# A change to a kernel

A Trainium2 kernel in Tile for eight cores. Each change is traced through the code before it is run; then its result is given, and at the end why.

## The inputs

From the reference program:

~~~python
D_MODEL = 1024
BATCH = 1
SEQ = 512
DEPTH = 1
D_MIX = D_MODEL
D_ATTN = D_MIX // 2
D_POOL = D_MIX - D_ATTN
HEAD_DIM = 64
ATTN_HEADS = D_ATTN // HEAD_DIM
DILATED_PATTERNS = ((128, 1), (512, 4), (2048, 16))
WBLK = 128
POOL_WINDOWS = (2, 4, 8, 16)
N_POOL_GROUPS = len(POOL_WINDOWS)
POOL_GROUP_DIM = D_POOL // N_POOL_GROUPS
PEER_HEADS = 8
N_KEYS = 128
N_EXPERTS = N_KEYS * N_KEYS
PEER_TOPK = 16
PEER_QDIM = 256
PEER_HALF = PEER_QDIM // 2
TOKEN_CHUNK = 128
EPS = 1e-6
NEG = -1e30
kernel_name = "hymba_dilated_pool_peer_block"
_drawn_inputs = setup_float32
def setup_float32(seed: int = 0) -> dict:
    key = jax.random.key(0)
    ks = jax.random.split(key, 13)
    f32 = jnp.float32
    x = jax.random.normal(ks[0], (BATCH, SEQ, D_MODEL), f32)
    norm_mix = 1.0 + 0.1 * jax.random.normal(ks[1], (DEPTH, D_MODEL), f32)
    w_in = jax.random.normal(ks[2], (DEPTH, D_MODEL, 3 * D_ATTN + D_POOL), f32) * D_MODEL ** -0.5
    w_pool = jax.random.normal(ks[3], (DEPTH, N_POOL_GROUPS, POOL_GROUP_DIM, POOL_GROUP_DIM), f32) * POOL_GROUP_DIM ** -0.5
    pool_scale = 1.0 + 0.1 * jax.random.normal(ks[4], (DEPTH, D_POOL), f32)
    w_out = jax.random.normal(ks[5], (DEPTH, D_MIX, D_MODEL), f32) * D_MIX ** -0.5
    norm_ffn = 1.0 + 0.1 * jax.random.normal(ks[6], (DEPTH, D_MODEL), f32)
    w_query = jax.random.normal(ks[7], (DEPTH, D_MODEL, PEER_HEADS * PEER_QDIM), f32) * D_MODEL ** -0.5
    sub_keys = jax.random.normal(ks[8], (DEPTH, PEER_HEADS, 2, N_KEYS, PEER_HALF), f32) * PEER_HALF ** -0.5
    expert_u = jax.random.normal(ks[9], (DEPTH, N_EXPERTS, D_MODEL), f32) * D_MODEL ** -0.5
    expert_v = jax.random.normal(ks[10], (DEPTH, N_EXPERTS, D_MODEL), f32) * PEER_TOPK ** -0.5
    norm_final = 1.0 + 0.1 * jax.random.normal(ks[11], (D_MODEL,), f32)
    return {"x": x, "norm_mix": norm_mix, "w_in": w_in, "w_pool": w_pool, "pool_scale": pool_scale,
            "w_out": w_out, "norm_ffn": norm_ffn, "w_query": w_query, "sub_keys": sub_keys,
            "expert_u": expert_u, "expert_v": expert_v, "norm_final": norm_final}
def setup_float32(seed=0):
    import zlib
    import numpy as np
    out = dict(_drawn_inputs(seed))
    spreads = {}
    factors = {}
    for name, (base, spread) in spreads.items():
        noise = np.random.default_rng([zlib.crc32(name.encode()), seed]).standard_normal(out[name].shape)
        drawn = base * np.exp(spread * noise) if base else spread * noise
        out[name] = __import__('jax').numpy.asarray(drawn.astype(out[name].dtype))
    for name, factor in factors.items():
        out[name] = (out[name] * factor).astype(out[name].dtype)
    return out
def setup_inputs():
    return {k: jnp.asarray(v).astype(jnp.bfloat16) for k, v in setup_float32(0).items()}
~~~

## The kernel

This version passes the check below.

~~~python
import numpy as np
import ml_dtypes
from concourse import mybir, bass
BF = mybir.dt.bfloat16
F32 = mybir.dt.float32
I32 = mybir.dt.int32
ALU = mybir.AluOpType
ACTF = mybir.ActivationFunctionType
RSQRT = ACTF.Abs_reciprocal_sqrt
AX = mybir.AxisListType
ALL = ("core_a", "core_b", "hbm")
NEG = -1e30
EPS = 1e-6
bf = ml_dtypes.bfloat16
def input_shard_spec():
    return {
        "expert_u": (None, ALL, None),
        "expert_v": (None, ALL, None),
        "w_query": (None, None, ALL),
        "sub_keys": (None, ALL, None, None, None),
    }
def _consts():
    q = np.arange(128)[:, None]
    k = np.arange(128)[None, :]
    def lnc(off):
        d = q - k + 128 * off
        c = ((d >= 0) & (d <= 128)).astype(int) + ((d >= 0) & (d % 4 == 0)) + ((d >= 0) & (d % 16 == 0))
        m = np.where(c > 0, np.log(np.maximum(c, 1)), NEG).astype(np.float32)
        hi = m.astype(bf)
        lo = np.where(c > 0, m - hi.astype(np.float32), 0.0).astype(bf)
        return hi, lo
    m0, m1, m2 = lnc(0), lnc(1), lnc(2)
    mask = np.concatenate([np.concatenate([m2[x], m2[x], m1[x], m0[x]], 1) for x in range(2)], 1)
    ident = np.eye(128, dtype=np.float32).astype(bf)
    p = np.arange(128)
    sel = (p[:, None] % 16 == np.arange(16)[None, :]).astype(np.float32)
    pat = np.concatenate([(p[:, None] // 8) == (p[None, :] // 8), (p[:, None] // 4) == (p[None, 0:64] // 4)], 1) / 1024.0
    code = np.broadcast_to(np.array([a * 16 + b for a, b in _cand()], np.float32), (128, 50))
    cb = np.concatenate([mask.astype(bf), sel.astype(bf), pat.astype(bf), code.astype(bf)], 1)
    bands = np.zeros((8, 128, 272), np.float32)
    inv = np.zeros((8, 64, 129), np.float32)
    for c in range(8):
        w = (2, 4, 8, 16)[c // 2]
        s = np.arange(128)[:, None]
        t = np.arange(128)[None, :]
        band = ((t - s >= 0) & (t - s < w)).astype(np.float32)
        eye = np.eye(128)
        bands[c, :, 0:128] = band - eye * np.minimum(t + 1, w)
        bands[c, :, 128:256] = band - eye * w
        bands[c, :, 256:272] = (t + 128 - s < w)[:, 0:16]
        inv[c, :, 0:128] = 1.0 / np.minimum(np.arange(128) + 1, w)
        inv[c, :, 128] = 1.0 / w
    return ident, cb, bands.astype(bf), inv
def _cand():
    out = [(0, b) for b in range(16)]
    out += [(a, 0) for a in range(1, 16)]
    out += [(1, b) for b in range(1, 8)]
    out += [(2, b) for b in range(1, 5)]
    out += [(3, b) for b in range(1, 4)]
    out += [(4, b) for b in range(1, 3)]
    out += [(a, 1) for a in range(5, 8)]
    return out
def kernel(tc, ins, outs):
    nc = tc.nc
    V, S, P, T = nc.vector, nc.scalar, nc.gpsimd, nc.tensor
    G8 = [list(range(8))]
    id_n, cb_n, bands_n, inv_n = _consts()
    id_d = nc.inline_tensor(id_n, name="c_id")
    cb_d = nc.inline_tensor(cb_n, name="c_bf")
    bands_d = nc.inline_tensor(bands_n, name="c_band")
    inv_d = nc.inline_tensor(inv_n, name="c_inv")
    SYNC = mybir.DependencyInfo(mybir.DependencyClass.Sync, mybir.DependencyReason.DATA)
    stream = []
    def paced(depth, **kw):
        d = nc.sync.dma_start(**kw)
        if len(stream) >= depth:
            tc.add_manual_dep(d.ins, stream[-depth].ins.name, SYNC, reason="pace the weight stream")
        stream.append(d)
        return d
    ET = mybir.EngineType
    with tc.sbuf_pool(name="sb", bufs=1) as sb, tc.psum_pool(name="ps", bufs=1) as ps, \
            tc.manual_schedule(engines={ET.PE, ET.Activation, ET.DVE, ET.Pool, ET.SP}):
        def bank(dt, n, name, tag="b", bufs=5):
            return ps.tile([128, n], dt, name=name, tag=tag, bufs=bufs)
        def after(d, instr):
            tc.add_manual_dep(d.ins, instr.ins.name, SYNC, reason="hold the weight stream")
        x = sb.tile([128, 4, 1024], BF, name="x", tag="t8", bufs=3)
        xv = ins["x"][0].rearrange("(a p) d -> p a d", p=128)
        ident_t = sb.tile([128, 128], BF, name="ident")
        ident = ident_t[:]
        vec = sb.tile([20, 128], BF, name="vec")
        nc.sync.dma_start(out=x[:, 0, :], in_=xv[:, 0, :])
        nc.sync.dma_start(out=ident, in_=id_d[:, :])
        nc.sync.dma_start(out=x[:, 1, :], in_=xv[:, 1, :])
        nc.sync.dma_start(out=vec[0:8], in_=ins["norm_mix"][0].rearrange("(a p) -> a p", p=128))
        for a in (2, 3):
            nc.sync.dma_start(out=x[:, a, :], in_=xv[:, a, :])
        pid = nc.sync.partition_id()
        win = sb.tile([128, 8, 4, 64], BF, name="win", tag="s4")
        wv = ins["w_in"][0].rearrange("(a p) (k c) -> p a k c", p=128, k=4)
        for k in range(4):
            nc.sync.dma_start(out=win[:, :, k, :], in_=wv[:, :, k, bass.ds(pid * 64, 64)])
        cb = sb.tile([128, 1024 + 16 + 192 + 50], BF, name="cb")
        nc.sync.dma_start(out=cb[:], in_=cb_d[:, :])
        bands = sb.tile([128, 272], BF, name="bands", tag="bands", bufs=1)
        inv = sb.tile([128, 129], F32, name="inv", tag="inv", bufs=1)
        xo = sb.tile([64, 1024], BF, name="xo", tag="s2", bufs=4)
        epst = sb.tile([128, 1], F32, name="epst")
        V.memset(epst[:], EPS)
        dummy = sb.tile([128, 1], F32, name="dummy")
        def preload(func):
            S.activation(out=dummy[:], in_=epst[:], func=func)
        preload(RSQRT)
        wrm = sb.tile([128, 512], BF, name="wrm")
        V.memset(wrm[:], 0.0)
        def stir(n):
            pw = bank(F32, 512, "pw")
            for _ in range(n):
                T.matmul(pw[:], wrm[:, 0:128], wrm[:], start=True, stop=True)
        stir(5)
        onesf_t = sb.tile([128, 128], F32, name="onesf")
        V.memset(onesf_t[:], 1.0)
        onesf = onesf_t[:]
        onesb_t = sb.tile([128, 128], BF, name="onesb")
        V.memset(onesb_t[:], 1.0)
        onesb = onesb_t[:]
        qsc = sb.tile([128, 1], F32, name="qsc")
        V.memset(qsc[0:64], 0.125)
        V.memset(qsc[64:128], 1.0)
        kz = sb.tile([128, 512], BF, name="kz", tag="kz", bufs=1)
        V.memset(kz[64:128], 0.0)
        woa, wop = [], []
        wa = []
        for g in range(4):
            w = sb.tile([128, 2, 1024], BF, name="w4", tag="w4", bufs=8)
            if g < 3:
                P.memset(w[64:128], 0.0)
            wa.append(w)
            woa += [w[:, 0, :], w[:, 1, :]]
        wpool = sb.tile([128, 4, 2, 128], BF, name="wpool", tag="wpool", bufs=1)
        P.memset(wpool[0:64], 0.0)
        smalls = [(vec[8:16], ins["norm_ffn"][0].rearrange("(a p) -> a p", p=128)),
                  (vec[16:20], ins["pool_scale"][0].rearrange("(a p) -> a p", p=128)),
                  (bands[:], bands_d[bass.ds(pid, 1), :, :].rearrange("o p f -> (o p) f")),
                  (inv[64:128], inv_d[bass.ds(pid, 1), :, :].rearrange("o p f -> (o p) f"))]
        xov = ins["x"][0].rearrange("(t r j) d -> r t j d", t=4, r=8)
        for t in range(4):
            smalls.append((xo[t * 16:(t + 1) * 16, :], xov[bass.ds(pid, 1), t].rearrange("o j d -> (o j) d")))
        big = [(wa[g][0:64], ins["w_out"][0, g * 128:(g + 1) * 128].rearrange("(r p) d -> p r d", p=64)) for g in range(4)]
        big.append((wpool[64:128], ins["w_pool"][0].rearrange("g (h p) d -> p g h d", h=2)))
        for g in range(2):
            w = sb.tile([128, 2, 1024], BF, name="w4", tag="w4", bufs=8)
            for h in range(2):
                big.append((w[:, h], ins["w_out"][0, 512 + g * 256 + h * 128:640 + g * 256 + h * 128]))
            wop += [w[:, 0, :], w[:, 1, :]]
        for n, (o, i) in enumerate(big):
            paced(3, out=o, in_=i)
            if n < len(smalls):
                nc.sync.dma_start(out=smalls[n][0], in_=smalls[n][1])
        mask = cb[:, 0:1024]
        vecT = sb.tile([128, 20], BF, name="vecT")
        gmix, gffn, pscale = vecT[:, 0:8], vecT[:, 8:16], vecT[:, 16:20]
        ss = sb.tile([128, 4], F32, name="ss")
        rstd = sb.tile([128, 4], F32, name="rstd")
        xT = sb.tile([128, 8, 512], BF, name="xT", tag="t8", bufs=3)
        winb = sb.tile([128, 8, 256], BF, name="winb", tag="g4", bufs=4)
        def fold(E, k):
            E.tensor_tensor(winb[:, :, k * 64:(k + 1) * 64], win[:, :, k, :],
                            gmix.unsqueeze(2).to_broadcast([128, 8, 64]), op=ALU.mult)
        def root(a0, a1):
            S.activation(out=rstd[:, a0:a1], in_=ss[:, a0:a1], func=RSQRT, scale=1.0 / 1024, bias=epst[:])
        for a in range(4):
            pt = ps.tile([128, 8, 128], BF, name="pt", tag="t", bufs=2)
            for k in range(8):
                T.transpose(pt[:, k, :], x[:, a, k * 128:(k + 1) * 128], ident)
            V.tensor_copy(xT[:, :, a * 128:(a + 1) * 128], pt[:])
            sq = sb.tile([128, 1024], BF, name="sq", tag="s2", bufs=4)
            S.activation(out=sq[:], in_=x[:, a, :], func=ACTF.Square, accum_out=ss[:, a:a + 1])
            if a == 0:
                pvec = ps.tile([128, 20], BF, name="pvec", tag="f", bufs=1)
                T.transpose(pvec[:, 0:8], vec[0:8], ident[0:8, 0:8])
                V.tensor_copy(gmix, pvec[:, 0:8])
            if a == 2:
                root(0, 3)
        root(3, 4)
        dg = sb.tile([128, 4, 128], F32, name="dg", tag="s2", bufs=4)
        prb = ps.tile([128, 512], F32, name="prb", tag="f", bufs=1)
        def rowscale(a0, a1):
            for a in range(a0, a1):
                S.mul(dg[:, a, :], ident, rstd[:, a:a + 1])
                T.matmul(prb[:, a * 128:(a + 1) * 128], onesf, dg[:, a, :], start=True, stop=True)
        fold(P, 1)
        fold(V, 0)
        fold(P, 3)
        fold(V, 2)
        P.memset(wa[3][64:128], 0.0)
        stir(2)
        rowscale(0, 4)
        pqk = bank(F32, 512, "pqk")
        for k in range(8):
            T.matmul(pqk[:], winb[:, k, 0:128], xT[:, k, :], start=(k == 0), stop=(k == 7))
        qT = sb.tile([128, 512], BF, name="qT", tag="qT", bufs=1)
        rb = sb.tile([128, 512], F32, name="rb", tag="s2", bufs=4)
        S.copy(rb[:], prb[:])
        preload(ACTF.Exp)
        V.scalar_tensor_tensor(kz[0:64], pqk[64:128, :], 1.0, rb[64:128, :], op0=ALU.mult, op1=ALU.mult)
        for c in (slice(384, 512), slice(0, 384)):
            V.scalar_tensor_tensor(qT[:, c], pqk[:, c], qsc[:], rb[:, c], op0=ALU.mult, op1=ALU.mult)
        ORD = (3, 2, 1, 0)
        psc, mx, den, pe, pn, ptp, pT = [[None] * 4 for _ in range(7)]
        prob = sb.tile([128, 8, 512], BF, name="prob", tag="t8", bufs=3)
        def masks(a):
            n = (a + 1) * 128
            psc[a] = bank(F32, 512, "psc")
            T.matmul(psc[a][:, 0:n], ident, mask[:, 512 - n:512], start=True, stop=False)
            T.matmul(psc[a][:, 0:n], ident, mask[:, 1024 - n:1024], start=False, stop=False)
        def score(a):
            n = (a + 1) * 128
            T.matmul(psc[a][:, 0:n], qT[:, a * 128:(a + 1) * 128], kz[:, 0:n], start=False, stop=True)
        def peak(a):
            n = (a + 1) * 128
            mx[a] = sb.tile([128, 1], F32, name="mx", bufs=4)
            V.tensor_reduce(mx[a][:], psc[a][:, 0:n], axis=AX.X, op=ALU.max, negate=True)
            pe[a] = prob[:, a]
            den[a] = sb.tile([128, 1], F32, name="den", bufs=4)
            S.activation(out=pe[a][:, 0:n], in_=psc[a][:, 0:n], func=ACTF.Exp, bias=mx[a][:], accum_out=den[a][:])
        msend = sb.tile([128, 8, 4, 16], BF, name="msend")
        po = [None] * 4
        sends = []
        def norm(a):
            n = (a + 1) * 128
            pn[a] = prob[:, 4 + a]
            V.reciprocal(den[a][:], den[a][:])
            d = V.tensor_scalar(pn[a][:, 0:n], pe[a][:, 0:n], den[a][:], None, op0=ALU.mult)
            ptp[a] = ps.tile([128, 4, 128], BF, name="ptp", tag="t", bufs=2)
            for b in range(a + 1):
                T.transpose(ptp[a][:, b, :], pn[a][:, b * 128:(b + 1) * 128], ident)
            return d
        def flip(a):
            pT[a] = prob[:, a].rearrange("p (b q) -> p b q", b=4)
            V.tensor_copy(pT[a][:, 0:a + 1, :], ptp[a][:, 0:a + 1, :])
        def windows():
            pwin = ps.tile([128, 4, 128], F32, name="pwin", tag="f", bufs=1)
            T.matmul(pwin[:, 0, :], vz[:, 0, :], bands[:, 0:128], start=True, stop=True)
            for a in range(1, 4):
                T.matmul(pwin[:, a, :], vz[:, a, :], bands[:, 128:256], start=True, stop=False)
                T.matmul(pwin[:, a, 0:16], vz[:, a - 1, :], bands[:, 256:272], start=False, stop=True)
            S.mul(msend[64:128, :, 1:4, :].rearrange("p s a j -> p a s j"),
                  pwin[64:128, 1:4, :].rearrange("p a (s j) -> p a s j", j=16), inv[64:128, 128:129])
            return pwin
        def window0(pwin):
            sends.append(V.tensor_tensor(msend[64:128, :, 0, :], pwin[64:128, 0, :].rearrange("p (s j) -> p s j", j=16),
                                         inv[64:128, 0:128].rearrange("p (s j) -> p s j", j=16), op=ALU.mult))
        def attend(a):
            if a % 2:
                po[a] = bank(F32, 256, "po")
            p_ = po[a | 1][:, a % 2 * 128:a % 2 * 128 + 128]
            for b in range(a + 1):
                T.matmul(p_, vz[:, b, :], pT[a][:, b, :], start=(b == 0), stop=(b == a))
            if a % 2 == 0:
                sends.append(S.copy(msend[0:64, :, a:a + 2, :].rearrange("p s a j -> p a s j"),
                                    po[a | 1][0:64, :].rearrange("p (a s j) -> p a s j", a=2, j=16)))
        vz = sb.tile([128, 4, 128], BF, name="vz")
        pvz = [ps.tile([128, 2, 128], F32, name="pvz", tag="f", bufs=1), None]
        def values(a):
            for k in range(8):
                T.matmul(pvz[a // 2][:, a % 2, :], xT[:, k, a * 128:(a + 1) * 128], winb[:, k, 128:256],
                         start=(k == 0), stop=(k == 7))
        def scale_values(a):
            S.mul(vz[:, a, :], pvz[a // 2][:, a % 2, :], rstd[:, a:a + 1])
        for a in ORD:
            masks(a)
        pvz[1] = ps.tile([128, 2, 128], F32, name="pvz2", tag="b", bufs=5)
        score(3)
        peak(3)
        score(2)
        peak(2)
        values(0)
        values(1)
        scale_values(0)
        scale_values(1)
        score(1)
        score(0)
        values(2)
        values(3)
        norm(3)
        peak(1)
        norm(2)
        scale_values(2)
        scale_values(3)
        peak(0)
        flip(3)
        pwin = windows()
        attend(3)
        norm(1)
        flip(2)
        attend(2)
        norm(0)
        flip(1)
        window0(pwin)
        attend(1)
        flip(0)
        attend(0)
        uv = ins["expert_u"][0].rearrange("(a p) c -> p a c", p=128)
        vv = ins["expert_v"][0].rearrange("(a p) c -> p a c", p=128)
        un = []
        def load_u(g, dep=None):
            u = sb.tile([128, 2, 1024], BF, name="un", tag="un", bufs=3)
            d = paced(2, out=u[:], in_=uv[:, 2 * g:2 * g + 2, :])
            if dep is not None:
                after(d, dep)
            un.append(u)
        u = sb.tile([128, 2, 1024], BF, name="un", tag="un", bufs=3)
        paced(4, out=u[:], in_=uv[:, 0:2, :])
        un.append(u)
        keys = sb.tile([128, 2, 128], BF, name="keys")
        paced(4, out=keys[:], in_=ins["sub_keys"][0, 0].rearrange("p k c -> k p c"))
        wq = sb.tile([128, 8, 256], BF, name="wq")
        wqv = ins["w_query"][0].rearrange("(a p) c -> p a c", p=128)
        paced(3, out=wq[:, 0:4], in_=wqv[:, 0:4])
        after(paced(3, out=wq[:, 4:8], in_=wqv[:, 4:8]), sends[-1])
        load_u(1)
        u34 = sb.tile([128, 4, 1024], BF, name="u34", tag="t8", bufs=3)
        ud = []
        def load_ud(g, u=None, dep=None):
            if u is None:
                u = sb.tile([128, 2, 1024], BF, name="ud", tag="un", bufs=3)[:]
            for q in range(4):
                kw = dict(out=u[32 * q:32 * q + 32].rearrange("p a (e c) -> p (a e) c", e=4),
                          in_=ins["expert_u"][0][g * 256:(g + 1) * 256, q * 256:(q + 1) * 256].rearrange("(a p) c -> p a c", p=32))
                if q == 0:
                    d = paced(2, **kw)
                    if dep is not None:
                        after(d, dep)
                else:
                    d = nc.sync.dma_start(**kw)
                    if q == 3:
                        stream[-1] = d
            ud.append(u)
        load_ud(2)
        load_ud(3, u34[:, 0:2, :])
        keyc_t = sb.tile([128, 128], I32, name="keyc")
        P.iota(keyc_t[:], pattern=[[1, 128]], base=0, channel_multiplier=0)
        keyc = keyc_t[:]
        code_t = sb.tile([128, 50], I32, name="code")
        P.tensor_copy(code_t[:], cb[:, 1232:1282])
        code = code_t[:]
        pat_t = sb.tile([128, 192], F32, name="pat")
        P.tensor_copy(pat_t[:], cb[:, 1040:1232])
        pat = [pat_t[:, 0:128], pat_t[0:64, 128:192]]
        sel_t = sb.tile([128, 4, 16, 4], BF, name="sel")
        P.memset(sel_t[:], 0.0)
        for kk in range(4):
            P.tensor_copy(sel_t[:, kk, :, kk], cb[:, 1024:1040])
        sel = sel_t[:].rearrange("p a j k -> p a (j k)")
        identf = sb.tile([128, 128], F32, name="identf")
        P.tensor_copy(identf[:], ident)
        mrecv = sb.tile([128, 8, 64], BF, name="mrecv")
        hall = [sb.tile([128, 8, 4, 64], BF, name=f"hall{h}") for h in range(2)]
        lrecv = sb.tile([128, 192], BF, name="lrecv")
        gx = [sb.tile([128, 8, 16, 16], BF, name=f"gx{t}") for t in range(4)]
        yrecv = [sb.tile([128, 8, 128], BF, name=f"yr{t}") for t in range(3)]
        ylast = [sb.tile([128, 512], BF, name=f"yl{h}") for h in range(2)]
        frecv = [sb.tile([128, 8, 128], BF, name=f"fr{t}") for t in range(3)]
        frecv.append(sb.tile([64, 8, 256], BF, name="fr3"))
        shared = [mrecv[:], hall[0][:], hall[1][:], lrecv[:]] + [g[:] for g in gx] + [y[:] for y in yrecv + ylast] + [f[:] for f in frecv]
        with tc.collective(replica_groups=G8, shared_outs=shared, sems=17) as cc:
            cc.remote_dma_broadcast_einops(mrecv[:], msend[:].rearrange("p s t j -> p s (t j)"),
                                           remote_sem=cc.sems[0], rearrange="R p S f -> S p R f")
            cc.wait_inc(cc.sems[0], 16, acquire=[mrecv[:]])
            iotab = sb.tile([128, 128, 16], BF, name="iotab")
            P.iota(iotab[:], pattern=[[1, 128], [0, 16]], base=0, channel_multiplier=0, allow_small_or_imprecise_dtypes=True)
            iota16 = sb.tile([128, 16, 16], BF, name="iota16")
            P.iota(iota16[:], pattern=[[1, 16], [0, 16]], base=0, channel_multiplier=0, allow_small_or_imprecise_dtypes=True)
            uT = sb.tile([128, 16, 8, 128], BF, name="uT")
            def prep_u(e, E):
                pu = ps.tile([128, 8, 128], BF, name="pu", tag="t", bufs=2)
                for k in range(8):
                    T.transpose(pu[:, k, :], un[e // 2][:, e % 2, k * 128:(k + 1) * 128], ident)
                if E is V:
                    V.tensor_copy(uT[:, e], pu[:])
                else:
                    S.copy(uT[:, e], pu[:])
            pv2 = ps.tile([128, 20], BF, name="pv2", tag="f", bufs=1)
            T.transpose(pv2[:], vec[:], ident[0:20, 0:20])
            V.tensor_copy(vecT[:, 8:20], pv2[:, 8:20])
            pxo = ps.tile([128, 8, 64], BF, name="pxo", tag="t", bufs=2)
            for k in range(8):
                T.transpose(pxo[:, k, :], xo[:, k * 128:(k + 1) * 128], ident[0:64, 0:64])
            xoT = sb.tile([128, 8, 64], BF, name="xoT")
            V.tensor_copy(xoT[:], pxo[:])
            preload(RSQRT)
            stir(1)
            prep_u(0, S)
            prep_u(1, S)
            pmx = bank(F32, 256, "pmx")
            for g in range(4):
                for h in range(2):
                    T.matmul(pmx[:, g * 64:(g + 1) * 64], wpool[:, g, h, :], mrecv[:, 2 * g + h, :],
                             start=(h == 0), stop=(h == 1))
            mixT = sb.tile([128, 4, 64], BF, name="mixT")
            V.tensor_tensor(mixT[:], pmx[:].rearrange("p (g t) -> p g t", g=4),
                            pscale.unsqueeze(2).to_broadcast([128, 4, 64]), op=ALU.mult)
            x2T = sb.tile([128, 8, 64], F32, name="x2T")
            sqT = sb.tile([128, 8, 64], BF, name="sqT")
            x2g = sb.tile([128, 8, 64], F32, name="x2g", tag="s2", bufs=4)
            for k0, k1 in ((0, 4), (4, 7), (7, 8)):
                px2 = bank(F32, 64 * (k1 - k0), "px2")
                for k in range(k0, k1):
                    o = px2[:, (k - k0) * 64:(k - k0 + 1) * 64]
                    kd = k * 128
                    for r in range(8):
                        T.matmul(o, woa[r][:, kd:kd + 128], mrecv[:, r, :], start=(r == 0), stop=False)
                    for g in range(4):
                        T.matmul(o, wop[g][:, kd:kd + 128], mixT[:, g, :], start=False, stop=(g == 3))
                ks = slice(k0, k1)
                V.tensor_tensor(x2T[:, ks], px2[:].rearrange("p (k t) -> p k t", k=k1 - k0), xoT[:, ks], op=ALU.add)
                S.activation(out=sqT[:, ks], in_=x2T[:, ks], func=ACTF.Square)
                V.tensor_tensor(x2g[:, ks], x2T[:, ks], gffn[:, ks].unsqueeze(2).to_broadcast([128, k1 - k0, 64]), op=ALU.mult)
            pss = bank(F32, 64, "pss")
            for k in range(8):
                T.matmul(pss[:], onesb, sqT[:, k, :], start=(k == 0), stop=(k == 7))
            r2 = sb.tile([128, 64], F32, name="r2")
            S.activation(out=r2[:], in_=pss[:], func=RSQRT, scale=1.0 / 1024, bias=epst[:])
            preload(ACTF.Gelu)
            hfT = sb.tile([128, 8, 64], BF, name="hfT", tag="qT", bufs=1)
            for hf in range(2):
                ks = slice(hf * 4, hf * 4 + 4)
                h_done = V.tensor_tensor(hfT[:, ks], x2g[:, ks], r2[:].unsqueeze(1).to_broadcast([128, 4, 64]), op=ALU.mult)
                cc.remote_dma_broadcast_einops(hall[hf][:].rearrange("p r k t -> p r (k t)"),
                                               hfT[:, ks].rearrange("p k t -> p (k t)"),
                                               remote_sem=cc.sems[1 if hf == 0 else 15], repeat="R p f -> S p R f")
                cc.wait_inc(cc.sems[1 if hf == 0 else 15], 16, acquire=[hall[hf][:]])
            pk = ps.tile([128, 2, 128], BF, name="pk", tag="f", bufs=1)
            for p_ in range(2):
                T.transpose(pk[:, p_, :], keys[:, p_, :], ident)
            keysT = sb.tile([128, 2, 128], BF, name="keysT")
            V.tensor_copy(keysT[:], pk[:])
            for e in range(2, 4):
                prep_u(e, S)
            def flip_u(e):
                V.transpose(out=uT[:, e].rearrange("p k (a c) -> p a k c", a=4),
                            in_=ud[e // 2 - 2][:, e % 2].rearrange("p (a k c) -> p a k c", a=4, k=8))
            for e in range(4, 8):
                flip_u(e)
            x2row = sb.tile([64, 8, 128], F32, name="x2row", tag="s4")
            for h in range(2):
                pxr = bank(F32, 512, "pxr")
                for k in range(4):
                    T.transpose(pxr[0:64, k * 128:(k + 1) * 128], x2T[:, h * 4 + k, :], identf[:])
                S.copy(x2row[:, h * 4:h * 4 + 4, :], pxr[0:64].rearrange("t (k c) -> t k c", k=4))
            load_ud(4, u34[:, 2:4, :], h_done)
            hallp = sb.tile([128, 4, 8, 2, 64], BF, name="hallp", tag="t8", bufs=3)
            for g in range(4):
                for q in range(4):
                    (nc.sync if q % 2 else nc.scalar).dma_start(
                        out=hallp[32 * g:32 * g + 32, q].rearrange("p r h t -> p r (h t)"),
                        in_=hall[g // 2][32 * q:32 * q + 32, :, g % 2 * 2:g % 2 * 2 + 2, :].rearrange("p r h t -> p r (h t)"))
            qr = sb.tile([128, 2, 4, 128], BF, name="qr", tag="s2", bufs=4)
            for p_ in range(2):
                pq = bank(F32, 512, "pq")
                for k in range(8):
                    mm = T.matmul(pq[:], wq[:, k, p_ * 128:(p_ + 1) * 128], hall[k // 4][:, :, k % 4, :], start=(k == 0), stop=(k == 7))
                    if p_ == 0 and k == 0:
                        q_first = mm
                S.copy(qr[:, p_].rearrange("p t (r j) -> p r t j", r=8),
                       pq[:].rearrange("p (r t j) -> p r t j", r=8, t=4))
            load_ud(5)
            x2d = nc.dram_tensor("x2_rows", [64, 1024], F32)
            d_out = paced(2, out=x2d[:, :], in_=x2row[:].rearrange("t k c -> t (k c)"))
            for g in range(6, 8):
                load_ud(g)
            vt = []
            for g in range(8):
                w = sb.tile([128, 2, 1024], BF, name="w4", tag="w4", bufs=8)
                paced(2, out=w[:], in_=vv[:, 2 * g:2 * g + 2, :])
                vt += [w[:, 0, :], w[:, 1, :]]
            x2r = sb.tile([128, 3, 128], F32, name="x2r", tag="wpool", bufs=1)
            x2l = sb.tile([64, 256], F32, name="x2l", tag="kz", bufs=1)
            for d in (paced(2, out=x2r[:], in_=x2d[0:48, :].rearrange("(t j) (k c) -> (j k) t c", t=3, k=8)),
                      paced(2, out=x2l[:], in_=x2d[48:64, :].rearrange("j (k c) -> (j k) c", k=4))):
                tc.add_manual_dep(d.ins, d_out.ins.name, SYNC, reason="rows written")
            gfin4 = sb.tile([64, 256], BF, name="gfin4")
            paced(2, out=gfin4[:], in_=ins["norm_final"].rearrange("(k c) -> k c", k=4).unsqueeze(0).to_broadcast([16, 4, 256]))
            gfin = sb.tile([128, 128], BF, name="gfin")
            paced(2, out=gfin[:], in_=ins["norm_final"].rearrange("(k c) -> k c", k=8).unsqueeze(0).to_broadcast([16, 8, 128]))
            act = [sb.tile([128, 8, 4, 128], BF, name="act", tag="t8", bufs=3) for _ in range(2)]
            def hidden(e):
                pa = bank(F32, 512, "pa")
                for k in range(8):
                    T.matmul(pa[:], uT[:, e, k, :], hall[k // 4][:, :, k % 4, :] if e < 4 else hallp[:, k % 4, :, k // 4, :], start=(k == 0), stop=(k == 7))
                S.activation(out=act[e // 8][:, e % 8].rearrange("p t (r j) -> p r t j", r=8),
                             in_=pa[:].rearrange("p (r t j) -> p r t j", r=8, t=4), func=ACTF.Gelu)
            for e in range(8, 10):
                flip_u(e)
            hidden(0)
            sc = sb.tile([128, 4, 2, 128], I32, name="sc", tag="s4")
            for t2 in range(2):
                psr = bank(F32, 512, "psr")
                for t in range(2):
                    for p_ in range(2):
                        c = (t * 2 + p_) * 128
                        T.matmul(psr[:, c:c + 128], qr[:, p_, t2 * 2 + t, :], keysT[:, p_, :], start=True, stop=True)
                V.scalar_tensor_tensor(sc[:, t2 * 2:t2 * 2 + 2].rearrange("p t h k -> p (t h) k"),
                                       psr[:].bitcast(I32).rearrange("p (c k) -> p c k", k=128), -128,
                                       keyc.unsqueeze(1).to_broadcast([128, 4, 128]),
                                       op0=ALU.bitwise_and, op1=ALU.bitwise_or)
            top = sb.tile([128, 4, 2, 16], F32, name="top", tag="inv", bufs=1)
            scf = sc[:].bitcast(F32)
            def top16(views):
                for o, v in views:
                    V.max(out=o[:, 0:8], in_=v)
                for o, v in views:
                    V.match_replace(out=v, in_to_replace=o[:, 0:8], in_values=v, imm_value=-3.0e38)
                for o, v in views:
                    V.max(out=o[:, 8:16], in_=v)
            for t in range(4):
                top16([(top[:, t, p_], scf[:, t, p_, :]) for p_ in range(2)])
                flip_u(10 + t)
            flip_u(14)
            flip_u(15)
            idx = sb.tile([128, 4, 2, 16], I32, name="idx")
            V.tensor_scalar(idx[:], top[:].bitcast(I32), 127, None, op0=ALU.bitwise_and)
            idxe = sb.tile([128, 2, 4, 16, 16], BF, name="idxe", tag="g4", bufs=4)
            for p_ in range(2):
                P.tensor_copy(idxe[:, p_], idx[:, :, p_, :].unsqueeze(3).to_broadcast([128, 4, 16, 16]))
            cand = sb.tile([128, 4, 50], F32, name="cand")
            def seg(o, n, a0, a1, b0, b1):
                ta = top[:, :, 0, a0:a1]
                tb = top[:, :, 1, b0:b1]
                if a1 - a0 == 1:
                    ta = ta.to_broadcast([128, 4, n])
                if b1 - b0 == 1:
                    tb = tb.to_broadcast([128, 4, n])
                V.tensor_tensor(cand[:, :, o:o + n], ta, tb, op=ALU.add)
            seg(0, 16, 0, 1, 0, 16)
            seg(16, 15, 1, 16, 0, 1)
            seg(31, 7, 1, 2, 1, 8)
            seg(38, 4, 2, 3, 1, 5)
            seg(42, 3, 3, 4, 1, 4)
            seg(45, 2, 4, 5, 1, 3)
            seg(47, 3, 5, 8, 1, 2)
            cp = sb.tile([128, 4, 50], I32, name="cp")
            V.scalar_tensor_tensor(cp[:], cand[:].bitcast(I32), -256, code.unsqueeze(1).to_broadcast([128, 4, 50]),
                                   op0=ALU.bitwise_and, op1=ALU.bitwise_or)
            cpf = cp[:].bitcast(F32)
            best = sb.tile([128, 4, 16], F32, name="best")
            top16([(best[:, t], cpf[:, t, :]) for t in range(4)])
            gt = sb.tile([128, 4, 16], F32, name="gt")
            V.tensor_tensor(gt[:], best[:], best[:, :, 0:1].to_broadcast([128, 4, 16]), op=ALU.subtract)
            pos = sb.tile([128, 2, 64], I32, name="pos")
            bi = best[:].bitcast(I32).rearrange("p t k -> p (t k)")
            V.tensor_scalar(pos[:, 0], bi, 255, 4, op0=ALU.bitwise_and, op1=ALU.logical_shift_right)
            V.tensor_scalar(pos[:, 1], bi, 15, None, op0=ALU.bitwise_and)
            posb = sb.tile([128, 2, 64], BF, name="posb")
            V.tensor_copy(posb[:], pos[:])
            lst = sb.tile([128, 3, 4, 16], BF, name="lst")
            eq = sb.tile([128, 8, 16, 16], BF, name="eq", tag="g4", bufs=4)
            V.tensor_tensor(eq[:], posb[:].rearrange("p h (t k) -> p (h t) k", t=4).unsqueeze(2).to_broadcast([128, 8, 16, 16]),
                            iota16[:].unsqueeze(1).to_broadcast([128, 8, 16, 16]), op=ALU.is_equal)
            V.tensor_tensor(eq[:], eq[:], idxe[:].rearrange("p h t a k -> p (h t) a k"), op=ALU.mult)
            for w in (8, 4, 2):
                V.tensor_tensor(eq[:, :, 0:w], eq[:, :, 0:w], eq[:, :, w:2 * w], op=ALU.add)
            V.tensor_tensor(lst[:, 0:2].rearrange("p h t k -> p (h t) k"), eq[:, :, 0], eq[:, :, 1], op=ALU.add)
            gs = sb.tile([128, 4], F32, name="gs")
            for e in range(1, 5):
                hidden(e)
            S.activation(out=gt[:], in_=gt[:], func=ACTF.Exp)
            V.tensor_reduce(gs[:], gt[:], axis=AX.X, op=ALU.add)
            V.reciprocal(gs[:], gs[:])
            V.tensor_tensor(lst[:, 2], gt[:], gs[:].unsqueeze(2).to_broadcast([128, 4, 16]), op=ALU.mult)
            for e in range(5, 10):
                hidden(e)
            lsend = sb.tile([16, 8, 4, 3, 16], BF, name="lsend", tag="s4")
            for t2 in range(2):
                pl = ps.tile([128, 8, 128], BF, name="pl", tag="t", bufs=2)
                for t in range(2):
                    for f in range(3):
                        T.transpose(pl[0:16, t * 3 + f, :], lst[:, f, t2 * 2 + t, :], ident)
                for t in range(2):
                    V.tensor_copy(lsend[:, :, t2 * 2 + t].rearrange("k s f j -> k f s j"),
                                  pl[0:16, t * 3:t * 3 + 3, :].rearrange("k f (s j) -> k f s j", s=8))
            cc.remote_dma_broadcast_einops(lrecv[:], lsend[:].rearrange("k s t f j -> k s (t f j)"),
                                           remote_sem=cc.sems[2], rearrange="R k S f -> S (R k) f")
            cc.wait_inc(cc.sems[2], 16, acquire=[lrecv[:]])
            lf = lrecv[:].rearrange("p (t f j) -> p t f j", t=4, f=3)
            oij = []
            def onehots(t):
                oi = sb.tile([128, 128, 16], BF, name="oi", tag="g4", bufs=4)
                oj = sb.tile([128, 128, 16], BF, name="oj", tag="g4", bufs=4)
                bc = lambda f: lf[:, t, f, :].unsqueeze(1).to_broadcast([128, 128, 16])
                V.tensor_tensor(oj[:], iotab[:], bc(1), op=ALU.is_equal)
                V.tensor_tensor(oj[:], oj[:], bc(2), op=ALU.mult)
                V.tensor_tensor(oi[:], iotab[:], bc(0), op=ALU.is_equal)
                oij.append((oi, oj))
            gsends = {}
            def dense(t, j4s):
                oi, oj = oij[t]
                if j4s[0] == 0:
                    gsends[t] = sb.tile([128, 8, 16, 16], BF, name="gsend", tag="un", bufs=3)
                gsend = gsends[t]
                for j4 in j4s:
                    pg = ps.tile([128, 4, 128], F32, name="pg", tag="t", bufs=2)
                    for j1 in range(4):
                        j = j4 * 4 + j1
                        T.matmul(pg[:, j1, :], oj[:, :, j], oi[:, :, j], start=True, stop=True)
                    S.copy(gsend[:, :, :, j4 * 4:j4 * 4 + 4].rearrange("p s i j -> p j s i"),
                           pg[:].rearrange("p j (s i) -> p j s i", s=8))
                if j4s[-1] == 3:
                    cc.remote_dma_broadcast_einops(gx[t][:].rearrange("p r i j -> p r (i j)"),
                                                   gsend[:].rearrange("p s i j -> p s (i j)"),
                                                   remote_sem=cc.sems[3 + t], rearrange="R p S f -> S p R f")
                    cc.wait_inc(cc.sems[3 + t], 16, acquire=[gx[t][:]])
            def gate(t, h):
                av = act[h][:, :, t, :].rearrange("p e (r j) -> p e r j", r=8)
                V.tensor_tensor(av, av, gx[t][:, :, h * 8:h * 8 + 8, :].rearrange("p r e j -> p e r j"), op=ALU.mult)
            onehots(0)
            onehots(1)
            hidden(10)
            hidden(11)
            hidden(12)
            dense(0, (0, 1))
            hidden(13)
            dense(0, (2, 3))
            onehots(2)
            hidden(14)
            dense(1, (0, 1))
            gate(0, 0)
            hidden(15)
            dense(1, (2, 3))
            gate(0, 1)
            onehots(3)
            py = [None] * 4
            def value(t, es, hs=(0, 1)):
                if es[0] == 0:
                    if hs[0] == 0:
                        py[t] = [None, None]
                    for h in hs:
                        py[t][h] = bank(F32, 512, "py")
                for e in es:
                    for h in hs:
                        T.matmul(py[t][h][:], act[e // 8][:, e % 8, t, :], vt[e][:, h * 512:(h + 1) * 512],
                                 start=(e == 0), stop=(e == 15))
            def reduce_out(t):
                ysend = sb.tile([128, 8, 128], BF, name="ysend", tag="s2", bufs=4)
                yf = ysend[:].rearrange("p k c -> p (k c)")
                S.copy(yf[:, 0:512], py[t][0][:])
                V.tensor_copy(yf[:, 512:1024], py[t][1][:])
                cc.remote_dma_broadcast_einops(yrecv[t][:], ysend[:], remote_sem=cc.sems[7 + t],
                                               rearrange="R (S p) k f -> S (p k) R f")
                cc.wait_inc(cc.sems[7 + t], 16, acquire=[yrecv[t][:]])
            def send_half(h, ysend):
                sem = cc.sems[10 if h == 0 else 16]
                cc.remote_dma_broadcast_einops(ylast[h][:], ysend[:], remote_sem=sem, rearrange="R (S p) f -> S (R p) f")
                cc.wait_inc(sem, 16, acquire=[ylast[h][:]])
            fin = {}
            def squares(t, y, n, c):
                fs = sb.tile([128, 1], F32, name="fs", bufs=2)
                fsq = sb.tile([128, 256], BF, name="fsq", tag="bands", bufs=1)
                S.activation(out=fsq[0:n, 0:c], in_=y, func=ACTF.Square, accum_out=fs[0:n])
                fin[t] = y, fs
            def total(t):
                acc = sb.tile([128, 128], F32, name="acc", bufs=2)
                V.tensor_reduce(acc[:], yrecv[t][:].rearrange("p r f -> p f r"), axis=AX.X, op=ALU.add)
                V.tensor_tensor(acc[:], acc[:], x2r[:, t, :], op=ALU.add)
                squares(t, acc[:], 128, 128)
            def total_last(half):
                if half == 0:
                    fin[3] = ps.tile([64, 256], F32, name="px3", tag="f", bufs=1)
                    T.matmul(fin[3][:], identf[0:64, 0:64], x2l[:], start=True, stop=False)
                for kk in range(half * 2, half * 2 + 2):
                    T.matmul(fin[3][:], sel[:, kk, :], ylast[half][:, kk % 2 * 256:kk % 2 * 256 + 256],
                             start=False, stop=(kk == 3))
                if half == 1:
                    squares(3, fin[3][:], 64, 256)
            def finish(t):
                y, fs = fin[t]
                n, c, k = (64, 256, 4) if t == 3 else (128, 128, 8)
                pfs = bank(F32, 1, "pfs")
                T.matmul(pfs[0:n], pat[t // 3], fs[0:n], start=True, stop=True)
                fr = sb.tile([128, 1], F32, name="frs", bufs=2)
                S.activation(out=fr[0:n], in_=pfs[0:n], func=RSQRT, bias=epst[0:n])
                fo = sb.tile([128, 256], BF, name="fo", bufs=2)
                V.scalar_tensor_tensor(fo[0:n, 0:c], y, fr[0:n], (gfin4 if t == 3 else gfin)[:], op0=ALU.mult, op1=ALU.mult)
                cc.remote_dma_broadcast_einops(frecv[t][:], fo[0:n, 0:c], remote_sem=cc.sems[11 + t], repeat="R p f -> S p R f")
                cc.wait_inc(cc.sems[11 + t], 16, acquire=[frecv[t][:]])
                ov = outs[0][0, t * 128:(t + 1) * 128].rearrange("(r j) (k c) -> (j k) r c", r=8, k=k)
                nc.sync.dma_start(out=ov, in_=frecv[t][:])
            preload(RSQRT)
            value(0, range(0, 8))
            dense(2, (0, 1))
            gate(1, 0)
            gate(1, 1)
            value(0, range(8, 16))
            dense(2, (2, 3))
            reduce_out(0)
            for c in range(2):
                value(1, range(c * 4, c * 4 + 4))
                dense(3, (c * 2,))
                dense(3, (c * 2 + 1,))
            gate(2, 0)
            gate(2, 1)
            total(0)
            value(1, range(8, 12))
            finish(0)
            value(1, range(12, 16))
            reduce_out(1)
            gate(3, 0)
            gate(3, 1)
            value(2, range(0, 10))
            total(1)
            value(2, range(10, 14))
            finish(1)
            value(2, range(14, 16))
            reduce_out(2)
            value(3, range(0, 12), (0,))
            total(2)
            value(3, range(12, 16), (0,))
            yh0 = sb.tile([128, 512], BF, name="yhalf", tag="s2", bufs=4)
            V.tensor_copy(yh0[:], py[3][0][:])
            send_half(0, yh0)
            finish(2)
            pq4 = [bank(F32, 256, "pq4") for _ in range(2)]
            for e in range(16):
                for h in range(2):
                    T.matmul(pq4[h][:], act[e // 8][:, e % 8, 3, :], vt[e][:, 512 + h * 256:768 + h * 256],
                             start=(e == 0), stop=(e == 15))
            yh1 = sb.tile([128, 512], BF, name="yhalf", tag="s2", bufs=4)
            S.copy(yh1[:, 0:256], pq4[0][:])
            V.tensor_copy(yh1[:, 256:512], pq4[1][:])
            send_half(1, yh1)
            total_last(0)
            total_last(1)
            finish(3)
~~~

## The check

Each version is built for the chip and then run in the instruction-level simulator with its race detector on. The run must end, and the outputs must be finite and agree with the reference within bounds. A version can fail by a data race, a semaphore race, a deadlock, NaN or inf, wrong values, a read of memory that it has not written, or a refusal by the build. The simulator fills memory that was never written with NaN and refuses most reads of bytes that still belong to an earlier tile. Tile gives a tile its slot at its first write; tiles of one tag take their slots in the order in which the code first writes them, while other ready work may be reordered; a deadlock over slots is found when the kernel is built.

## Change 1, to the kernel above

~~~diff
--- before.py
+++ after.py
@@ -443,7 +443,8 @@
                             in_=ud[e // 2 - 2][:, e % 2].rearrange("p (a k c) -> p a k c", a=4, k=8))
             for e in range(4, 8):
                 flip_u(e)
-            x2row = sb.tile([64, 8, 128], F32, name="x2row", tag="s4")
+            sc = sb.tile([128, 4, 2, 128], I32, name="sc", tag="w4", bufs=8)
+            x2row = sb.tile([64, 8, 128], F32, name="x2row", tag="w4", bufs=8)
             for h in range(2):
                 pxr = bank(F32, 512, "pxr")
                 for k in range(4):
@@ -453,7 +454,7 @@
             hallp = sb.tile([128, 4, 8, 2, 64], BF, name="hallp", tag="t8", bufs=3)
             for g in range(4):
                 for q in range(4):
-                    (nc.sync if q % 2 else nc.scalar).dma_start(
+                    (nc.sync if q % 2 else nc.gpsimd).dma_start(
                         out=hallp[32 * g:32 * g + 32, q].rearrange("p r h t -> p r (h t)"),
                         in_=hall[g // 2][32 * q:32 * q + 32, :, g % 2 * 2:g % 2 * 2 + 2, :].rearrange("p r h t -> p r (h t)"))
             qr = sb.tile([128, 2, 4, 128], BF, name="qr", tag="s2", bufs=4)
@@ -494,7 +495,6 @@
             for e in range(8, 10):
                 flip_u(e)
             hidden(0)
-            sc = sb.tile([128, 4, 2, 128], I32, name="sc", tag="s4")
             for t2 in range(2):
                 psr = bank(F32, 512, "psr")
                 for t in range(2):
@@ -517,8 +517,6 @@
             for t in range(4):
                 top16([(top[:, t, p_], scf[:, t, p_, :]) for p_ in range(2)])
                 flip_u(10 + t)
-            flip_u(14)
-            flip_u(15)
             idx = sb.tile([128, 4, 2, 16], I32, name="idx")
             V.tensor_scalar(idx[:], top[:].bitcast(I32), 127, None, op0=ALU.bitwise_and)
             idxe = sb.tile([128, 2, 4, 16, 16], BF, name="idxe", tag="g4", bufs=4)
@@ -580,6 +578,8 @@
                 for t in range(2):
                     V.tensor_copy(lsend[:, :, t2 * 2 + t].rearrange("k s f j -> k f s j"),
                                   pl[0:16, t * 3:t * 3 + 3, :].rearrange("k f (s j) -> k f s j", s=8))
+            flip_u(14)
+            flip_u(15)
             cc.remote_dma_broadcast_einops(lrecv[:], lsend[:].rearrange("k s t f j -> k s (t f j)"),
                                            remote_sem=cc.sems[2], rearrange="R k S f -> S (R k) f")
             cc.wait_inc(cc.sems[2], 16, acquire=[lrecv[:]])
~~~

### Trace

1. The diff, hunk by hunk.
 - `sc` `[128,4,2,128]` I32 is now created before `x2row`, and both move from tag `s4` to `w4` with `bufs=8`.
 - The even-`q` `hallp` DMAs move from the scalar queue to gpsimd (SBUF to SBUF, bf16, tag `t8`).
 - The old `tile()` line of `sc` is deleted.
 - `flip_u(14)` and `flip_u(15)` leave the spot after the `top16` loop.
 - Both reappear after the `lsend` copies. They read `ud[5]` (tag `un`) and write `uT[:, 14]` and `uT[:, 15]`.

2. Sizes under `w4`. A `w4` tile is 2*1024*2 = 4096 bytes per partition. `sc` is 4*2*128*4 = 4096, and `x2row` is 8*128*4 = 4096. The slot size stays the same and no slot is added. `s4` keeps `win` (8*4*64*2 = 4096) and `lsend` (8*4*3*16*2 = 3072). Space does not grow.

3. Does `s4` still turn over? `win` is read last by the four `fold` calls, and `lsend` is written much later, after `lst`. One slot serves both, so this closes.

4. The users of `w4` in order of first write. The four `wa` tiles come first: `P.memset(w[64:128], 0.0)` for g 0..2, then the DMA into `wa[3][0:64]`. The two `wop` tiles follow. That takes slots 0 to 5. Next in the code is `S.copy(x2row[:, h * 4:h * 4 + 4, :], ...)`, which takes slot 6. Then `for g in range(8)` writes the eight `vt` tiles with `paced(2, out=w[:], in_=vv[...])`. After `hidden(0)`, `V.scalar_tensor_tensor(sc[...], ...)` writes `sc`.

5. Does the early `tile()` call give `sc` a slot ahead of the `vt` tiles? A slot is given at the first write, not at the call. The first write to `sc` stands in the `psr` loop, which the code reaches after the `vt` loop. The order is therefore six weight tiles, `x2row`, eight `vt` tiles, `sc`: sixteen tiles over eight slots.

6. Handing out the slots. The first `vt` tile takes the free slot 7. The six after it need the slots of `wa` and `wop`, which come free once the `px2` matmuls have read `woa` and `wop`; those run before `hfT`. The eighth `vt` tile needs the slot of `x2row`, freed when `d_out`, the DMA `paced(2, out=x2d[:, :], in_=x2row[:]...)`, has read it. That DMA is ahead of the `vt` loads on the same queue, and `x2row` needs only `x2T` and `identf`. So far nothing blocks. All eight slots now hold `vt`.

7. `sc` is the sixteenth tile and needs one of the `vt` slots back. When does the earliest come free? Each `vt[e]` is read by `value(t, ...)` for t 0 to 2, by `value(3, ..., (0,))`, and at the end by the `pq4` loop over e 0 to 15. No `vt` tile is finished before that loop.

8. Can those matmuls run without `sc`? `value(0, ...)` uses `act[..][:, .., 0, :]` after `gate(0, h)`, which multiplies by `gx[0]`. `gx[0]` comes from `gsend`, thus from `onehots(0)`, thus from `lrecv`, `lsend`, `lst`, `best`, `cand`, `top`, and finally `scf = sc[:].bitcast(F32)`. The write to `sc` waits for the release of a `vt` tile, whose readers wait for `sc`. That cycle has no exit on any schedule. In addition, the Vector queue is held at the `sc` write, ahead of `gate`.

9. The gpsimd DMAs. Same dtype on both sides, no transpose, SBUF on both sides: the Trainium skill's DMA page allows plain copies from GpSimd through software descriptors. They read `hall`, which `cc.wait_inc(..., acquire=[hall[hf][:]])` has acquired. Even and odd `q` write different `hallp` rows or columns. Tile orders the `hidden(4)` reads by the tile's dependences. Closed.

10. The moved flips. `hidden(14)` is the first reader of `uT[:, 14]`, and it comes after `onehots(2)`, later than the new spot. `ud[5]` shares `un` (three slots) with `gsend`; the order is `un`, `un`, `ud(2)`, `ud(5)`, `ud(6)`, `ud(7)`, then `gsend` for t 0, 1, 2. The third `gsend` needs the slot of `ud(7)`, after `flip_u(15)`, which is earlier in the code. Closed.

11. Weighing. The moved flips, the gpsimd DMAs and the `s4` tag hold up. The tag `w4` has nine tiles that must be alive together against eight slots: eight `vt` tiles and `sc`, with `sc` last in line and needed by everything that would free a `vt` tile. The forecast is a deadlock over slots, found when the kernel is built.

Verdict before the run: it deadlocks (chance of passing: 3 in 100).

### Result

The version deadlocked.

~~~text
concourse.bass_interp.DeadlockException: Deadlock detected!
Tile pa_923 (needed by I-924, InstMatmult from kernel.py::492) is waiting for a slot of tag 'b' of pool 'ps' (bufs=5); all of that tag's slots are held by pa_893, pa_903, pa_913, psr_764, psr_770.
Tile sc_654 (needed by I-769, InstTensorScalarPtr from kernel.py::504) is waiting for a slot of tag 'w4' of pool 'sb' (bufs=8); all of that tag's slots are held by w4_726, w4_728, w4_730, w4_732, w4_734, w4_736, w4_738, w4_740.
If the tiles on a line above must be live at the same time, raise bufs= for their tag or give some of them another tag.
Core 0, ins I-775, InstTensorScalarPtr from kernel.py::504 deadlocked waiting for instruction I-769, InstTensorScalarPtr from kernel.py::504 to start in instruction I-775
Core 0, ins I-777, InstMax from kernel.py::512 deadlocked waiting for instruction I-769, InstTensorScalarPtr from kernel.py::504 to complete in instruction I-777
Core 0, ins I-777, InstMax from kernel.py::512 deadlocked waiting for instruction I-775, InstTensorScalarPtr from kernel.py::504 to start in instruction I-777
Core 0, ins I-778, InstMax from kernel.py::512 deadlocked waiting for instruction I-777, InstMax from kernel.py::512 to start in instruction I-778
Core 0, ins I-779, InstMatchReplace from kernel.py::514 deadlocked waiting for instruction I-777, InstMax from kernel.py::512 to complete in instruction I-779
Core 0, ins I-779, InstMatchReplace from kernel.py::514 deadlocked waiting for instruction I-769, InstTensorScalarPtr from kernel.py::504 to complete in instruction I-779
Core 0, ins I-779, InstMatchReplace from kernel.py::514 deadlocked waiting for instruction I-778, InstMax from kernel.py::512 to start in instruction I-779
Core 0, ins I-780, InstMatchReplace from kernel.py::514 deadlocked waiting for instruction I-769, InstTe
~~~

## Trying a fix

Steps 7 and 8 found it: `sc_654`, needed by I-769, is the ninth claimant on `w4`, whose eight slots `w4_726` to `w4_740` hold `vt`. Only the tag of `sc` is at fault. A repair must supply a slot outside `w4`; `s4` is free then.

~~~diff
--- before.py
+++ after.py
@@ -444,5 +444,5 @@
             for e in range(4, 8):
                 flip_u(e)
-            sc = sb.tile([128, 4, 2, 128], I32, name="sc", tag="w4", bufs=8)
+            sc = sb.tile([128, 4, 2, 128], I32, name="sc", tag="s4")
             x2row = sb.tile([64, 8, 128], F32, name="x2row", tag="w4", bufs=8)
             for h in range(2):
~~~

The order in `s4` becomes `win`, `sc`, `lsend`. The four folds release `win`, and the reads of `top16` release `sc` before `lsend` is written. The slot stays 4096 bytes, so space does not grow. In `w4`, `x2row` leaves after `d_out` and frees the slot for the eighth `vt`. The `sc` writes also release the two `psr` tiles that tag `b` holds. The remaining risk is a second fault in the gpsimd copies or the moved flips, which looks small. Chance of passing: 90 in 100.

The patched version passed the check.

The run confirms that with `sc` back on `s4` the check passes; it was not run on a chip. The patch cures the deadlock and gives up only the new tag of `sc`. "Ninth claimant" holds for tiles live together; by first write `sc` is the sixteenth. As to the slots alone, the slot need not lie outside `w4`, as the try had it: `bufs=9` on `w4` would also break the cycle, since `sc` could then take the slot of `x2row`. So would a tag of its own, again as to the slots alone. Each takes 4096 bytes more per partition, whose fit no run shows. The gpsimd copies and moved flips passed together; neither was tested alone.

## Why change 1 failed

Tile's rule decides the case: a slot is given at the first write, in code order, so the early `tile()` call reserves nothing for `sc`. Before the change `sc` shared `s4` with `win`, `x2row` and `lsend`. Each of those can be released before the next is written, and none is a `vt` tile, so the write to `sc` waited for nothing that depended on `sc`.

On a chip. The build stops while the instructions are being ordered, so no program exists and nothing reaches a chip.

The trace in hindsight. The forecast was right. Steps 4 to 8 decided it, and they hold. Step 10 ends its list for tag `un` one tile short, in "then `gsend` for t 0, 1, 2": `dense(3, ...)` makes a fourth `gsend`, which can take the slot of `gsend` 0 once that tile has been sent, so the step's conclusion is not affected. The patched version keeps `x2row` on `w4`, the gpsimd DMAs and the moved flips, so the check accepts them together.

To carry over. When a tile is moved to another tag, list that tag's tiles by first write, not by `tile()` call, and ask whether the tiles holding its slots can be released before the moved tile is written, and whether the moved tile can be released before a later tile needs its slot.
